# Two-layer hybrid transformer trunk with dense and mixture-of-experts blocks

A Trainium2 kernel in raw Bass, and a series of changes to it. Each change is traced through the code, then its result is given.

The kernel runs two layers over 256 tokens: layer 0 has a dense feed-forward block, and layer 1 sends each token to two of eight experts. In layer 1 the tensor, scalar and vector engines each run `n_steps` expert steps (8 or 16), while the sync engine streams weight chunks through seven ring slots. In each step the tensor engine gathers 128 token slots, computes seven blocks of gate and up products in banks 0 and 1, transposes through bank 2, accumulates the down product in banks 3 and 4, and scatters through banks 7, 3 and 4. Banks 5 and 6 carry the gathered tokens, which `take_xg` scales into `xg`. A semaphore pair per bank orders this: `moe_full[b]` counts the tensor engine's fills, and `moe_free[b]` counts the reads that the scalar and vector engines have finished.

## The inputs

The reference program's inputs, by name, type and shape:

~~~text
x: float32 [1, 256, 1024]
p: float32 [2, 1, 256, 256]
positions: int32 [1, 256]
attn_norm_g: float32 [2, 1024]
w_in: float32 [2, 1024, 2472]
conv_dw_w: float32 [2, 31, 256]
conv_dw_b: float32 [2, 256]
conv_ln_g: float32 [2, 256]
conv_ln_b: float32 [2, 256]
ssd_conv_w: float32 [2, 4, 1024]
ssd_conv_b: float32 [2, 1024]
ssd_dt_bias: float32 [2, 8]
ssd_a_log: float32 [2, 8]
ssd_d: float32 [2, 8]
ssd_norm_g: float32 [2, 512]
mla_q_norm_g: float32 [2, 256]
mla_w_uq: float32 [2, 256, 384]
mla_kv_norm_g: float32 [2, 128]
mla_w_ukv: float32 [2, 128, 512]
w_out: float32 [2, 1024, 1024]
ffn_norm_g: float32 [2, 1024]
dense_w_gate: float32 [1, 1024, 3584]
dense_w_up: float32 [1, 1024, 3584]
dense_w_down: float32 [1, 3584, 1024]
moe_router: float32 [1, 1024, 8]
moe_w_gate: float32 [1, 8, 1024, 3584]
moe_w_up: float32 [1, 8, 1024, 3584]
moe_w_down: float32 [1, 8, 3584, 1024]
ple_norm_g: float32 [2, 1024]
ple_w_gate: float32 [2, 1024, 1024]
ple_w_proj: float32 [2, 256, 1024]
final_norm_g: float32 [1024]
~~~

## The kernel

This version passes the check below. Parts that the changes do not touch are left out, as marked.

~~~python
from contextlib import ExitStack
import numpy as np
import concourse.bass as bass
from concourse import mybir
F32 = mybir.dt.float32
I32 = mybir.dt.int32
U32 = mybir.dt.uint32
ALU = mybir.AluOpType
ACT = mybir.ActivationFunctionType
AX = mybir.AxisListType
P = 128
D = 1024
KT = D // P
SEQ = 256
NT = SEQ // P
DEPTH = 2
PLE = 256
CONVW = 256
CK = 31
SSDW = 512
SH = 8
SHD = SSDW // SH
SG = 2
SN = 128
SCONV = 4
XBC = SSDW + 2 * SG * SN
XT = XBC // P
MH = 4
NOPE = 64
ROPE = 32
HR = ROPE // 2
VD = 64
QD = NOPE + ROPE
QRANK = 256
KVRANK = 128
FF = 3584
FB = 512
NCB = FF // FB
FKT = FF // P
NE = 8
RMS_EPS = 1e-6
LN_EPS = 1e-5
C_CONV, C_Z, C_XBC = 0, 2 * CONVW, 2 * CONVW + SSDW
C_SM = C_XBC + XBC
SMW = SH + QRANK + KVRANK + ROPE
IN_COLS = C_SM + SMW
S_CQ, S_CKV, S_KR = SH, SH + QRANK, SH + QRANK + KVRANK
B_SIZE = NT * SMW + 2 * NT * SSDW + 2 * NT * MH * QD + NT * MH * VD + 2 * MH * SEQ + 3 * SEQ
SLOTS = 7
SLOT = 4096
EXPERT_CHUNKS = 3 * NCB
assert EXPERT_CHUNKS % SLOTS == 0
NEG = -1e30
def layout(parts):
    at, out = 0, {}
    for name, n in parts:
        out[name] = at
        at += n
    return out, at
CONST_PARTS = [("ident", P), ("tri", P), ("ones", P), ("group", P), ("iota", P), ("mask", 2 * P), ("inv", HR)]
LAYER_PARTS = [("g_attn", KT), ("g_ffn", KT), ("g_ple", KT), ("cw", 2 * CK), ("cb", 2), ("lng", 2), ("lnb", 2),
               ("sw", XT * SCONV), ("sb", XT), ("dtb", SH), ("alog", SH), ("dskip", SH), ("sng", SSDW // P),
               ("qg", 2), ("kvg", 1)]
CONST_AT, CONST_N = layout(CONST_PARTS)
LAYER_AT, LAYER_N = layout(LAYER_PARTS)
def trunk(nc, params, x, p, positions, w_in, w_uq, w_ukv, w_out, dense_g, dense_u, dense_d, router,
          moe_g, moe_u, moe_d, ple_g, ple_p, final_g, out):
    with ExitStack() as ctx:
        def sb(name, n, dt=F32):
            return ctx.enter_context(nc.sbuf_tensor(name, [P, n], dt))
        def sem(name):
            return ctx.enter_context(nc.semaphore(name))
# ... lines 73 to 87 left out
        psum = ctx.enter_context(nc.psum_tensor("psum", [P, 8, 512], F32))
# ... lines 89 to 91 left out
        def const(name, n=P):
            return par[:, CONST_AT[name]:CONST_AT[name] + n]
        def lp(L, name, i=0, n=1):
            a = CONST_N + L * LAYER_N + LAYER_AT[name] + i
            return par[:, a:a + n]
# ... lines 97 to 99 left out
            def __init__(self, buf, at, end):
                self.buf, self.at, self.end = buf, at, end
            def __call__(self, n):
                a, self.at = self.at, self.at + n
                assert self.at <= self.end, (self.at, self.end)
                return self.buf[:, a:a + n]
# ... lines 106 to 134 left out
        YW = SSDW + MH * VD
# ... lines 136 to 176 left out
        STEPS = 2 * NE
# ... lines 178 to 204 left out
            def __init__(self):
                self.full = [sem(f"full{b}") for b in range(8)]
                self.free = [sem(f"free{b}") for b in range(8)]
                self.count = [0] * 8
                self.uses = {}
            def fill(self, pe, name, b):
                if self.count[b]:
                    pe.wait_ge(self.free[b], self.count[b])
                self.count[b] += 1
                self.uses[name] = (b, self.count[b])
                return psum[:, b, :]
            def is_full(self, name):
                return self.full[self.uses[name][0]]
            def filled(self, eng, name):
                b, n = self.uses[name]
                eng.wait_ge(self.full[b], n)
                return psum[:, b, :]
            def is_free(self, name):
                return self.free[self.uses[name][0]]
            def taken(self, name):
                b, n = self.uses[name]
                return self.free[b], n
        banks = Banks()
        moe_full = [sem(f"moe_full{b}") for b in range(8)]
        moe_free = [sem(f"moe_free{b}") for b in range(8)]
        MOE_FILLS = [NCB, NCB, NCB + 1, 2, 2, 1, 1, 2]
        def cols(w, c0, n, k=KT):
            return w.rearrange("(k p) n -> p k n", p=P)[:, :, c0:c0 + n], k, n
        def layer_front(L):
            wi, wo = w_in[L], w_out[L]
            return [cols(wi, C_CONV, 512), cols(wi, C_XBC, 512), cols(wi, C_XBC + 512, 512),
                    cols(wi, C_SM, SMW), cols(wi, C_Z, 512), cols(wo, 0, 512), cols(wo, 512, 512)]
        def layer_ple(L):
            return [cols(ple_g[L], 0, 512), cols(ple_g[L], 512, 512), cols(ple_p[L], 0, D, 2)]
        def swiglu_chunk(g, u, d, k):
            if k < 2 * NCB:
                return cols(g if k % 2 == 0 else u, (k // 2) * FB, FB)
            j = k - 2 * NCB
            return d.rearrange("(k p) n -> p k n", p=P)[:, 4 * j:4 * j + 4, :], 4, D
# ... lines 244 to 248 left out
        def slot_view(s, k, n):
            return ring[:, s * SLOT:s * SLOT + k * n].rearrange("p (k n) -> p k n", k=k)
        def loads_before(g, s=None):
            return g // SLOTS + 1
        block = ctx.enter_context(nc.Block())
        @block.tensor
        def _(pe):
            mm, tr = nc.tensor.matmul, nc.tensor.transpose
            chunk_no = [0]
            def chunk(k, n):
                g = chunk_no[0]
                chunk_no[0] += 1
                pe.wait_ge(loaded[g % SLOTS], 16 * loads_before(g))
                return slot_view(g % SLOTS, k, n)
            def chunk_read(name):
                b, n = banks.uses[name]
                last_reader.append((banks.full[b], n))
            def transpose_x(key):
                for b in range(4):
                    o = banks.fill(pe, (key, b), b)
                    for q in range(2):
                        for t in range(NT):
                            kt = 2 * b + q
                            last = tr(o[:, q * SEQ + t * P:q * SEQ + t * P + P], xs[:, t, kt * P:kt * P + P], ident)
                    last.then_inc(banks.is_full((key, b)), 1)
            def wait_xT(key):
                for b in range(4):
                    pe.wait_ge(*banks.taken((key, b)))
            def tokens_by_cols(key, lhs, k, w, n, c0, b, t):
                o = banks.fill(pe, key, b)
                for kt in range(k):
                    last = mm(o[:, 0:n], lhs[:, kt, t * P:t * P + P], w[:, kt, c0:c0 + n],
                              start=kt == 0, stop=kt == k - 1)
                last.then_inc(banks.is_full(key), 1)
# ... lines 283 to 460 left out
            def hidden_T(key, b, t, cb):
                o = banks.fill(pe, key, b)
                for q in range(4):
                    last = tr(o[:, q * P:q * P + P], hs[:, t, q * P:q * P + P], ident)
                last.then_inc(banks.is_full(key), 1)
            def dense():
# ... lines 467 to 481 left out
                for j in range(NCB):
# ... lines 483 to 497 left out
                    if j < NCB - 1:
                        last.then_inc(down_used, 1)
                        last_reader.append((down_used, j + 1))
                    else:
                        chunk_read(("d", 1, 1))
            def ple(L, wait_chunk):
                pe.wait_ge(ptok_in, 16 * (L + 1))
                o = banks.fill(pe, ("pT", L), 7)
                for k in range(2):
                    for t in range(NT):
                        last = tr(o[:, k * SEQ + t * P:k * SEQ + t * P + P], ptok[:, t, k * P:k * P + P], ident)
                last.then_inc(banks.is_full(("pT", L)), 1)
                pe.wait_ge(xs_ready, 2 * (3 * L + 3))
                transpose_x(("n", 3 * L + 2))
                wait_xT(("n", 3 * L + 2))
                for half in range(2):
                    w = wait_chunk(KT, 512)
                    for t in range(NT):
                        tokens_by_cols(("pg", L, half, t), xT, KT, w, 512, 0, 4 + t if half == 0 else 0 + t, t)
                    chunk_read(("pg", L, half, 1))
                pe.wait_ge(*banks.taken(("pT", L)))
                w = wait_chunk(2, D)
                for half in range(2):
                    for t in range(NT):
                        tokens_by_cols(("pp", L, half, t), pT, 2, w, 512, half * 512,
                                       [6, 7, 2, 3][2 * half + t], t)
                chunk_read(("pp", L, 1, 1))
            pe.wait_ge(params_in, 16)
            for L in range(DEPTH):
                pe.wait_ge(xs_ready, 2 * (3 * L + 1))
                transpose_x(("n", 3 * L))
                wait_xT(("n", 3 * L))
                mixers(L)
                pe.wait_ge(xs_ready, 2 * (3 * L + 2))
                transpose_x(("n", 3 * L + 1))
                wait_xT(("n", 3 * L + 1))
                if L == 0:
                    dense()
                    ple(0, chunk)
            for t in range(NT):
                o = banks.fill(pe, ("lg", t), 4 + t)
                for kt in range(KT):
                    last = mm(o[:, 0:NE], xT[:, kt, t * P:t * P + P], rt_v[:, kt, :], start=kt == 0, stop=kt == KT - 1)
                last.then_inc(banks.is_full(("lg", t)), 1)
            pe.wait_ge(chosen_ready, 1)
            o = banks.fill(pe, ("rank",), 6)
            mm(o[:, 0:NE], tri, chosen[:, 0:NE], start=True, stop=True)
            mm(o[:, NE:2 * NE], tri, chosen[:, NE:2 * NE], start=True, stop=False)
            mm(o[:, NE:2 * NE], ones, chosen[:, 0:NE], start=False, stop=True)
            mm(o[:, 2 * NE:3 * NE], ones, chosen[:, 0:NE], start=True, stop=False)
            mm(o[:, 2 * NE:3 * NE], ones, chosen[:, NE:2 * NE], start=False, stop=True).then_inc(
                banks.is_full(("rank",)), 1)
            for b in range(8):
                pe.wait_ge(banks.free[b], banks.count[b])
            pe.wait_ge(flag_ready, 1)
            n_steps = pe.value_load(flag[0:1, 0:1], min_val=NE, max_val=2 * NE)
            def gather(step):
                pe.wait_ge(sel_ready, step + 1)
                for half in range(2):
                    pe.wait_ge(moe_free[5 + half], step)
                    o = psum[:, 5 + half, :]
                    for q in range(4):
                        kt = 4 * half + q
                        for t in range(NT):
                            last = mm(o[:, q * P:q * P + P], xs[:, t, kt * P:kt * P + P], sel[:, t, :],
                                      start=t == 0, stop=t == NT - 1)
                    last.then_inc(moe_full[5 + half], 1)
            gather(0)
            with pe.Fori(0, n_steps) as e:
                def moe_chunk(c, k, n):
                    g = N0 + c
                    pe.wait_ge(loaded[g % SLOTS], e * (16 * EXPERT_CHUNKS // SLOTS) + 16 * loads_before(g))
                    return slot_view(g % SLOTS, k, n)
                def hidden(cb):
                    pe.wait_ge(moe_free[1], e * NCB + cb + 1)
                    pe.wait_ge(moe_free[2], e * (NCB + 1) + cb + 1)
                    for q in range(4):
                        last = tr(psum[:, 2, q * P:q * P + P], hs[:, cb % 2, q * P:q * P + P], ident)
                    last.then_inc(moe_full[2], 1)
                pe.wait_ge(moe_free[5], e + 1)
                pe.wait_ge(moe_free[6], e + 1)
                for cb in range(NCB):
                    for u in range(2):
                        w = moe_chunk(2 * cb + u, KT, FB)
                        pe.wait_ge(moe_free[u], e * NCB + cb)
                        for kt in range(KT):
                            last = mm(psum[:, u, :], xg[:, kt, :], w[:, kt, :], start=kt == 0, stop=kt == KT - 1)
                        last.then_inc(moe_full[u], 1)
                        if u == 0 and cb == 0:
                            pe.wait_ge(selg_ready, e + 1)
                            pe.wait_ge(moe_free[2], e * (NCB + 1))
                            for t in range(NT):
                                last = tr(psum[:, 2, t * P:t * P + P], selg[:, t, :], ident)
                            last.then_inc(moe_full[2], 1)
                        elif u == 0:
                            hidden(cb - 1)
                for half in range(2):
                    pe.wait_ge(moe_free[3 + half], e * 2)
                for j in range(NCB):
                    w = moe_chunk(2 * NCB + j, 4, D)
                    if j == 1:
                        hidden(NCB - 1)
                    pe.wait_ge(moe_free[2], e * (NCB + 1) + j + 2)
                    for half in range(2):
                        for q in range(4):
                            kt = 4 * j + q
                            last = mm(psum[:, 3 + half, :], hT[:, kt, 0:P], w[:, q, half * 512:half * 512 + 512],
                                      start=kt == 0, stop=kt == FKT - 1)
                        if j == NCB - 1:
                            last.then_inc(moe_full[3 + half], 1)
                    if j < NCB - 1:
                        last.then_inc(moe_down_used, 1)
                gather(e + 1)
                pe.wait_ge(moe_free[3], e * 2 + 1)
                pe.wait_ge(moe_free[4], e * 2 + 1)
                for i, (b, n) in enumerate(((7, 0), (3, 1), (4, 1), (7, 1))):
                    t, half = divmod(i, 2)
                    pe.wait_ge(moe_free[b], e * 2 + n)
                    mm(psum[:, b, :], selgT[:, t, :], ysb[:, half * 512:half * 512 + 512],
                       start=True, stop=True).then_inc(moe_full[b], 1)
            for b in range(8):
                extra = 1 if b in (5, 6) else 0
                pe.wait_ge(moe_free[b], n_steps * MOE_FILLS[b] + extra)
            def chunk_after(k, n):
                g = N0 + chunk_after_no[0]
                chunk_after_no[0] += 1
                pe.wait_ge(loaded[g % SLOTS], n_steps * (16 * EXPERT_CHUNKS // SLOTS) + 16 * loads_before(g))
                return slot_view(g % SLOTS, k, n)
            chunk_after_no = [0]
            ple(1, chunk_after)
        @block.sync
        def _(sp):
            def load(g, src, k, n):
                sp.dma_start(slot_view(g % SLOTS, k, n), src).then_inc(loaded[g % SLOTS], 16)
            sp.dma_start(h, x[0].rearrange("(t p) d -> p t d", p=P)).then_inc(x_in, 16)
            for g, (src, k, n) in enumerate(before_moe):
                if g >= SLOTS:
                    sp.wait_ge(*last_reader[g - SLOTS])
                load(g, src, k, n)
            def expert(e, weights, prior):
                for c in range(EXPERT_CHUNKS):
                    if c < SLOTS:
                        prior(c)
                    else:
                        r = c - SLOTS
                        sp.wait_ge(moe_full[r % 2], e * NCB + r // 2 + 1)
                    load(N0 + c, *swiglu_chunk(*weights, c))
            expert(0, (moe_g[0, 0], moe_u[0, 0], moe_d[0, 0]), lambda c: sp.wait_ge(*last_reader[N0 + c - SLOTS]))
            sp.wait_ge(flag_ready, 1)
            n_steps = sp.value_load(flag[0:1, 0:1], min_val=NE, max_val=2 * NE)
            def prior_in_loop(e):
                def wait(c):
                    if c < SLOTS - 1:
                        sp.wait_ge(moe_down_used, e * (NCB - 1) + c + 1 - (NCB - 1))
                    else:
                        sp.wait_ge(moe_full[4], e * 2 - 1)
                return wait
            last_step = sp.value_load(flag[0:1, 1:2], min_val=NE - 1, max_val=2 * NE - 1)
            with sp.Fori(1, n_steps) as e:
                ex = sp.snap(e % NE)
                def pick(w):
                    return w[0, bass.ds(ex, 1)].rearrange("a k n -> (a k) n")
                expert(e, (pick(moe_g), pick(moe_u), pick(moe_d)), prior_in_loop(e))
            for c, (src, k, n) in enumerate(after_moe):
                sp.wait_ge(moe_down_used, last_step * (NCB - 1) + c + 1)
                load(N0 + c, src, k, n)
            for t in range(NT):
                sp.wait_ge(out_ready, t + 1)
                sp.dma_start(out[0, t * P:t * P + P, :], xs[:, t, :]).then_inc(out_done, 16)
            sp.wait_ge(out_done, 16 * NT)
        @block.gpsimd
        def _(pool):
            pool.dma_start(par[:, :], params).then_inc(params_in, 16)
            pool.dma_start(pos_i[:, :], positions).then_inc(pos_in, 16)
            for L in range(DEPTH):
                if L:
# ... lines 674 to 681 left out
        def dense_hT(act, A, cb):
            for t in range(NT):
                o = banks.filled(act, ("hT", cb, t))
                A(hT[:, 4 * cb:4 * cb + 4, t * P:t * P + P], o.rearrange("p (k s) -> p k s", k=4),
                  ACT.Copy).then_inc(banks.is_free(("hT", cb, t)), 1)
        @block.scalar
        def _(act):
            A = nc.scalar.activation
            def norm(k, h_done):
                act.wait_ge(*h_done)
                for t in range(NT):
                    A(xs[:, t, :], h[:, t, :], ACT.Square, accum_out=ss[:, t:t + 1]).then_inc(sumsq, 1)
                act.wait_ge(ms_ready, k + 1)
                A(rms, ms, ACT.Sqrt).then_inc(rms_ready, 1)
            def take_xT(k, L, gain):
                for b in (1, 3):
                    o = banks.filled(act, (("n", k), b))
                    for q in range(2):
                        kt = 2 * b + q
                        last = A(xT[:, kt, :], o[:, q * SEQ:q * SEQ + SEQ], ACT.Copy, scale=lp(L, gain, kt))
                    last.then_inc(banks.is_free((("n", k), b)), 1)
# ... lines 703 to 775 left out
                A(c2, c2, ACT.Sqrt).then_inc(crms_ready, 1)
                for j in range(3):
                    o = banks.filled(act, ("prT", L, j))
                    A(prT_f[:, j * 512:(j + 1) * 512], o, ACT.Copy).then_inc(banks.is_free(("prT", L, j)), 1)
                act.wait_ge(chn_ready, L + 1)
                for m in range(2):
                    last = A(yT[:, m, :], cacc[:, m, :], ACT.Silu, scale=lp(L, "lng", m), bias=lp(L, "lnb", m))
                last.then_inc(yT_ready, 1)
                act.wait_ge(ygz_ready, L + 1)
                for t in range(NT):
                    for g in range(SG):
                        A(dx[:, t, g * SEQ:g * SEQ + SEQ], ytok[:, t, g * SEQ:g * SEQ + SEQ], ACT.Square,
                          accum_out=gss[:, 2 * t + g:2 * t + g + 1]).then_inc(gss_ready, 1)
                act.wait_ge(gms_ready, L + 1)
                A(grm, gms, ACT.Sqrt).then_inc(grm_ready, 1)
            def sq_junk(n):
                return xd.rearrange("p t c -> p (t c)")[:, 0:n]
            act.wait_ge(trig_arg, 1)
            A(sin_t, tr0, ACT.Sin)
            A(cos_t, tr1, ACT.Sin).then_inc(trig_ready, 1)
            for L in range(DEPTH):
                norm(3 * L, (h_ready, L) if L else (x_in, 16))
                take_xT(3 * L, L, "g_attn")
                mixers(L)
                norm(3 * L + 1, banks.taken(("o", L, 1, 1)))
                take_xT(3 * L + 1, L, "g_ffn")
                if L == 0:
                    h_done = banks.taken(("d", 1, 1))
                    for cb in range(NCB):
                        for t in range(NT):
                            o = banks.filled(act, ("g", cb, t))
                            if cb:
                                act.wait_ge(*banks.taken(("u", cb - 1, t)))
                            A(sg[:, t, :], o, ACT.Silu).then_inc(banks.is_free(("g", cb, t)), 1)
                        if cb:
                            dense_hT(act, A, cb - 1)
                    dense_hT(act, A, NCB - 1)
                else:
                    act.wait_ge(dv_ready, 1)
                    A(ev, dv, ACT.Exp).then_inc(ev_ready, 1)
                    act.wait_ge(flag_ready, 1)
                    n_steps = act.value_load(flag[0:1, 0:1], min_val=NE, max_val=2 * NE)
                    def take_xg(stepno):
                        act.wait_ge(moe_full[6], stepno + 1)
                        for q in range(4):
                            last = A(xg[:, 4 + q, :], psum[:, 6, q * P:q * P + P], ACT.Copy,
                                     scale=lp(1, "g_ffn", 4 + q))
                        last.then_inc(moe_free[6], 1)
                    take_xg(0)
                    with act.Fori(0, n_steps) as e:
                        for cb in range(NCB + 1):
                            if cb < NCB:
                                act.wait_ge(moe_full[0], e * NCB + cb + 1)
                                if cb >= 2:
                                    act.wait_ge(moe_free[1], e * NCB + cb - 1)
                                A(sg[:, cb % 2, :], psum[:, 0, :], ACT.Silu).then_inc(moe_free[0], 1)
                            act.wait_ge(moe_full[2], e * (NCB + 1) + cb + 1)
                            if cb == 0:
                                A(selgT.rearrange("p t s -> p (t s)"), psum[:, 2, 0:NT * P], ACT.Copy).then_inc(
                                    moe_free[2], 1)
                            else:
                                A(hT[:, 4 * cb - 4:4 * cb, 0:P], psum[:, 2, :].rearrange("p (k s) -> p k s", k=4),
                                  ACT.Copy).then_inc(moe_free[2], 1)
                        take_xg(e + 1)
                    h_done = (moe_free[7], n_steps * MOE_FILLS[7])
                o = banks.filled(act, ("pT", L))
                A(pT.rearrange("p k s -> p (k s)"), o, ACT.Copy).then_inc(banks.is_free(("pT", L)), 1)
                norm(3 * L + 2, h_done)
                take_xT(3 * L + 2, L, "g_ple")
                for half in range(2):
                    for t in range(NT):
                        o = banks.filled(act, ("pg", L, half, t))
                        buf = sg if half == 0 else hs
                        A(buf[:, t, :], o, ACT.Sigmoid).then_inc(banks.is_free(("pg", L, half, t)), 1)
            norm(3 * DEPTH, (h_ready, DEPTH))
        @block.vector
        def _(dve):
            V = nc.vector
            steps = [0]
            def step(ins):
                steps[0] += 1
                ins.then_inc(dve_step, 1)
                dve.wait_ge(dve_step, steps[0])
            def norm(k):
                dve.wait_ge(sumsq, NT * (k + 1))
                V.tensor_scalar(ms, ss, 1.0 / D, RMS_EPS, ALU.mult, ALU.add).then_inc(ms_ready, 1)
                dve.wait_ge(rms_ready, k + 1)
                step(V.reciprocal(rstd, rms))
                for t in range(NT):
                    V.tensor_scalar(xs[:, t, :], h[:, t, :], rstd[:, t:t + 1], None, ALU.mult).then_inc(xs_ready, 1)
            def take_xT(k, L, gain):
                for b in (0, 2):
                    o = banks.filled(dve, (("n", k), b))
                    for q in range(2):
                        kt = 2 * b + q
                        last = V.tensor_scalar(xT[:, kt, :], o[:, q * SEQ:q * SEQ + SEQ], lp(L, gain, kt), None,
                                               ALU.mult)
                    last.then_inc(banks.is_free((("n", k), b)), 1)
            def bc(v, n):
                return v.unsqueeze(len(v.shape)).to_broadcast(list(v.shape) + [n])
            def heads(v, n=SH):
                return v.rearrange("p (h d) -> p h d", h=n)
            def rotate(x1, x2, c, s, t1, t2, t3, t4):
                V.tensor_tensor(t1, x1, c, ALU.mult)
                V.tensor_tensor(t2, x2, s, ALU.mult)
                V.tensor_tensor(t3, x1, s, ALU.mult)
                step(V.tensor_tensor(t4, x2, c, ALU.mult))
                V.tensor_tensor(x1, t1, t2, ALU.subtract)
                return V.tensor_tensor(x2, t3, t4, ALU.add)
            def mixers(L):
                V.memset(cpad[:, :, 0:CK - 1], 0.0)
                V.memset(xpad[:, :, 0:SCONV - 1], 0.0).then_inc(pads_ready, 1)
                dve.wait_ge(pads_ready, L + 1)
                dve.wait_ge(*banks.taken(("conv", L, 1)))
                o = banks.filled(dve, ("conv", L, 0))
                V.tensor_tensor(cpad[:, :, CK - 1:], o.rearrange("p (m s) -> p m s", m=2),
                                csq, ALU.mult).then_inc(banks.is_free(("conv", L, 0)), 1)
                dve.wait_ge(*banks.taken(("conv", L, 0)))
                def conv_taps(j0, j1):
                    for j in range(j0, j1):
                        for m in range(2):
                            src, w = cpad[:, m, j:j + SEQ], lp(L, "cw", m * CK + j)
                            if j == 0:
                                ins = V.tensor_scalar(cacc[:, m, :], src, w, lp(L, "cb", m), ALU.mult, ALU.add)
                            else:
                                ins = V.scalar_tensor_tensor(out=cacc[:, m, :], in0=src, scalar=w,
                                                             in1=cacc[:, m, :], op0=ALU.mult, op1=ALU.add)
# ... lines 903 to 907 left out
                for j in range(4):
                    dve.wait_ge(*banks.taken(("xbc", L, j)))
                    for i in range(SCONV):
                        for m in (2 * j, 2 * j + 1):
                            src, w = xpad[:, m, i:i + SEQ], lp(L, "sw", m * SCONV + i)
                            if i == 0:
                                ins = V.tensor_scalar(xbcT[:, m, :], src, w, None, ALU.mult)
                            else:
                                ins = V.scalar_tensor_tensor(out=xbcT[:, m, :], in0=src, scalar=w,
                                                             in1=xbcT[:, m, :], op0=ALU.mult, op1=ALU.add)
# ... lines 918 to 1064 left out
                for j in range(3):
                    o = banks.filled(dve, ("yT", L, j))
                    for q in range(2):
                        m = 2 * j + q
                        src = o[:, q * SEQ:q * SEQ + SEQ]
                        if j < 2:
                            last = V.tensor_scalar(yT[:, 2 + m, :], src, lp(L, "sng", m), None, ALU.mult)
                        else:
                            last = V.tensor_copy(yT[:, 2 + m, :], src)
                    last.then_inc(banks.is_free(("yT", L, j)), 1)
# ... lines 1075 to 1079 left out
            def embed(L):
                for half in range(2):
                    buf = sg if half == 0 else hs
                    for t in range(NT):
                        dve.wait_ge(*banks.taken(("pg", L, half, t)))
                        o = banks.filled(dve, ("pp", L, half, t))
                        V.tensor_tensor(buf[:, t, :], o, buf[:, t, :], ALU.mult).then_inc(
                            banks.is_free(("pp", L, half, t)), 1)
                        dve.wait_ge(*banks.taken(("pp", L, half, t)))
                        v = h[:, t, half * 512:half * 512 + 512]
                        last = V.tensor_tensor(v, v, buf[:, t, :], ALU.add)
                last.then_inc(h_ready, 1)
            def experts():
# ... lines 1093 to 1099 left out
                    V.tensor_copy(topi[:, 2 * t:2 * t + 2], tinyi[:, t * 8:t * 8 + 2])
                    step(V.tensor_tensor(dv[:, t:t + 1], tt[:, 1:2], tt[:, 0:1], ALU.subtract))
                V.tensor_copy(g2, dv).then_inc(dv_ready, 1)
                dve.wait_ge(ev_ready, 1)
                step(V.tensor_scalar(g1, ev, 1.0, None, ALU.add))
                step(V.reciprocal(g1, g1))
                step(V.tensor_tensor(g2, ev, g1, ALU.mult))
                for t in range(NT):
                    c = slice(t * NE, t * NE + NE)
                    V.tensor_scalar(o1[:, c], iota[:, 0:NE], topi[:, 2 * t:2 * t + 1], None, ALU.is_equal)
                    step(V.tensor_scalar(o2[:, c], iota[:, 0:NE], topi[:, 2 * t + 1:2 * t + 2], None, ALU.is_equal))
                V.tensor_tensor(chosen, o1, o2, ALU.add).then_inc(chosen_ready, 1)
                for t in range(NT):
                    c = slice(t * NE, t * NE + NE)
                    step(V.tensor_scalar(gate_of[:, t, 0:NE], o1[:, c], g1[:, t:t + 1], None, ALU.mult))
                    step(V.scalar_tensor_tensor(out=gate_of[:, t, 0:NE], in0=o2[:, c], scalar=g2[:, t:t + 1],
                                                in1=gate_of[:, t, 0:NE], op0=ALU.mult, op1=ALU.add))
                    V.tensor_copy(gate_of[:, t, NE:2 * NE], gate_of[:, t, 0:NE])
                V.memset(slot_of[:, :, STEPS:], -1.0)
                step(V.memset(gate_of[:, :, STEPS:], 0.0))
                o = banks.filled(dve, ("rank",))
                V.tensor_copy(cnt, o[:, 2 * NE:3 * NE])
                V.tensor_tensor(rank, o[:, 0:NT * NE], chosen, ALU.mult).then_inc(banks.is_free(("rank",)), 1)
                dve.wait_ge(*banks.taken(("rank",)))
                r3 = rank.rearrange("p (t e) -> p t e", t=NT)
                V.tensor_scalar(slot_of[:, :, 0:NE], r3, -1.0, None, ALU.add)
                V.tensor_scalar(slot_of[:, :, NE:2 * NE], r3, -1.0 - P, None, ALU.add)
                step(V.tensor_reduce(mx, cnt, AX.X, ALU.max))
                step(V.tensor_scalar(mx, mx, P + 0.5, float(NE), ALU.is_gt, ALU.mult))
                V.tensor_scalar(flag[:, 0:1], mx, float(NE), None, ALU.add)
                V.tensor_scalar(flag[:, 1:2], mx, NE - 1.0, None, ALU.add).then_inc(flag_ready, 1)
                dve.wait_ge(flag_ready, 1)
                n_steps = dve.value_load(flag[0:1, 0:1], min_val=NE, max_val=2 * NE)
                def build_sel(stepno):
                    for t in range(NT):
                        col = slot_of[:, t, bass.ds(stepno, 1)] if not isinstance(stepno, int) else slot_of[:, t, 0:1]
                        last = V.tensor_scalar(sel[:, t, :], iota, col, None, ALU.is_equal)
                    last.then_inc(sel_ready, 1)
                def take_xg(stepno):
                    dve.wait_ge(moe_full[5], stepno + 1)
                    for q in range(4):
                        last = V.tensor_scalar(xg[:, q, :], psum[:, 5, q * P:q * P + P], lp(1, "g_ffn", q), None,
                                               ALU.mult)
                    last.then_inc(moe_free[5], 1)
                build_sel(0)
                take_xg(0)
                with dve.Fori(0, n_steps) as e:
                    for t in range(NT):
                        last = V.tensor_scalar(selg[:, t, :], iota, slot_of[:, t, bass.ds(e, 1)],
                                               gate_of[:, t, bass.ds(e, 1)], ALU.is_equal, ALU.mult)
                    last.then_inc(selg_ready, 1)
                    dve.wait_ge(moe_full[6], e + 1)
                    build_sel(e + 1)
                    for cb in range(NCB):
                        dve.wait_ge(moe_free[0], e * NCB + cb + 1)
                        if cb >= 2:
                            dve.wait_ge(moe_full[2], e * (NCB + 1) + cb)
                        dve.wait_ge(moe_full[1], e * NCB + cb + 1)
                        V.tensor_tensor(hs[:, cb % 2, :], psum[:, 1, :], sg[:, cb % 2, :], ALU.mult).then_inc(
                            moe_free[1], 1)
                    for half in range(2):
                        dve.wait_ge(moe_full[3 + half], e * 2 + 1)
                        V.tensor_copy(ysb[:, half * 512:half * 512 + 512], psum[:, 3 + half, :]).then_inc(
                            moe_free[3 + half], 1)
                    take_xg(e + 1)
                    for i, (b, n) in enumerate(((7, 1), (3, 2), (4, 2), (7, 2))):
                        t, half = divmod(i, 2)
                        dve.wait_ge(moe_full[b], e * 2 + n)
                        v = h[:, t, half * 512:half * 512 + 512]
                        V.tensor_tensor(v, v, psum[:, b, :], ALU.add).then_inc(moe_free[b], 1)
                dve.wait_ge(moe_free[7], n_steps * MOE_FILLS[7])
            dve.wait_ge(params_in, 16)
            dve.wait_ge(pos_in, 16)
            step(V.tensor_copy(posf, pos_i[:, :]))
            for t in range(NT):
                last = V.tensor_scalar(tr0[:, t * HR:t * HR + HR], const("inv", HR), posf[:, t:t + 1], None, ALU.mult)
            step(last)
            two_pi = 2 * np.pi
            big = 1.5 * 2 ** 23
            step(V.tensor_scalar(tr1, tr0, 1 / two_pi, big, ALU.mult, ALU.add))
            step(V.tensor_scalar(tr1, tr1, -big, None, ALU.add))
            c1 = 6.28125
            c2 = float(np.floor((two_pi - c1) * 2 ** 17) / 2 ** 17)
            c3 = float(np.floor((two_pi - c1 - c2) * 2 ** 28) / 2 ** 28)
            c4 = float(np.float32(two_pi - c1 - c2 - c3))
            for c in (c1, c2, c3, c4):
                step(V.scalar_tensor_tensor(out=tr0, in0=tr1, scalar=-c, in1=tr0, op0=ALU.mult, op1=ALU.add))
            pi = 3.1415925
            step(V.tensor_scalar(tr0, tr0, pi, -pi, ALU.min, ALU.max))
            step(V.scalar_tensor_tensor(out=tr2, in0=tr0, scalar=-1.0, in1=tr0, op0=ALU.mult, op1=ALU.min))
            V.tensor_scalar(tr1, tr2, float(np.pi / 2), None, ALU.add).then_inc(trig_arg, 1)
            for L in range(DEPTH):
                if L == 0:
                    dve.wait_ge(x_in, 16)
                norm(3 * L)
                take_xT(3 * L, L, "g_attn")
                mixers(L)
                norm(3 * L + 1)
                take_xT(3 * L + 1, L, "g_ffn")
                if L == 0:
                    for cb in range(NCB):
                        for t in range(NT):
                            if cb:
                                banks.filled(dve, ("hT", cb - 1, t))
                            dve.wait_ge(*banks.taken(("g", cb, t)))
                            o = banks.filled(dve, ("u", cb, t))
                            V.tensor_tensor(hs[:, t, :], o, sg[:, t, :], ALU.mult).then_inc(
                                banks.is_free(("u", cb, t)), 1)
                    for t in range(NT):
                        for half in range(2):
                            o = banks.filled(dve, ("d", t, half))
                            v = h[:, t, half * 512:half * 512 + 512]
                            V.tensor_tensor(v, v, o, ALU.add).then_inc(banks.is_free(("d", t, half)), 1)
                else:
                    experts()
                norm(3 * L + 2)
                take_xT(3 * L + 2, L, "g_ple")
                embed(L)
            k = 3 * DEPTH
            dve.wait_ge(sumsq, NT * (k + 1))
            V.tensor_scalar(ms, ss, 1.0 / D, RMS_EPS, ALU.mult, ALU.add).then_inc(ms_ready, 1)
            dve.wait_ge(rms_ready, k + 1)
            step(V.reciprocal(rstd, rms))
            dve.wait_ge(gfin_in, 16)
            for t in range(NT):
                V.scalar_tensor_tensor(out=xs[:, t, :], in0=h[:, t, :], scalar=rstd[:, t:t + 1], in1=gfin,
                                       op0=ALU.mult, op1=ALU.mult).then_inc(out_ready, 1)
def _constants():
    i = np.arange(P)
    group = (i[:, None] // 64 == i[None, :] // 64) / np.float32(64)
    mask = np.zeros((P, 2 * P))
    mask[:, P:] = np.where(i[:, None] >= i[None, :], 0.0, NEG)
    inv = np.float32(10000.0) ** (-np.arange(0, ROPE, 2, dtype=np.float32) / np.float32(ROPE))
    parts = [np.eye(P), i[:, None] <= i[None, :], np.ones((P, P)), group, np.tile(i, (P, 1)), mask,
             np.tile(inv, (P, 1))]
    return [a.astype(np.float32) for a in parts]
def _by_partition(a):
    a = np.asarray(a)
    return np.moveaxis(a.reshape(a.shape[:-1] + (-1, P)), -1, 0)
def _spread(a):
    return np.broadcast_to(np.asarray(a)[None], (P,) + np.asarray(a).shape)
def kernel(**inputs):
# ... lines 1242 to 1262 left out
    args = [nc.dram_tensor("in_" + n, a.shape, mybir.dt.from_np(a.dtype), kind="ExternalInput").ap()
            for n, a in arrays.items()]
    out = nc.dram_tensor("out", (1, SEQ, D), F32, kind="ExternalOutput").ap()
# ... lines 1266 to 1269 left out
~~~

## The check

Each version is built for the chip and then run in the instruction-level simulator with its race detector on. The run must end, and the outputs must be finite and agree with the reference within bounds. A version can fail by a data race (a PSUM bank conflict among them), a semaphore race, a deadlock, NaN or inf, wrong values, a read of memory that it has not written, or a refusal by the build. The simulator fills memory that was never written with NaN and refuses most reads of bytes that still belong to an earlier tile.

## Change 1, to the kernel above

~~~diff
--- before.py
+++ after.py
@@ -562,6 +562,8 @@
                             last = mm(o[:, q * P:q * P + P], xs[:, t, kt * P:kt * P + P], sel[:, t, :],
                                       start=t == 0, stop=t == NT - 1)
                     last.then_inc(moe_full[5 + half], 1)
+            for b in range(8):
+                pe.sem_inc(moe_free[b], 1)
             gather(0)
             with pe.Fori(0, n_steps) as e:
                 def moe_chunk(c, k, n):
@@ -569,8 +571,8 @@
                     pe.wait_ge(loaded[g % SLOTS], e * (16 * EXPERT_CHUNKS // SLOTS) + 16 * loads_before(g))
                     return slot_view(g % SLOTS, k, n)
                 def hidden(cb):
-                    pe.wait_ge(moe_free[1], e * NCB + cb + 1)
-                    pe.wait_ge(moe_free[2], e * (NCB + 1) + cb + 1)
+                    pe.wait_ge(moe_free[1], e * NCB + cb + 2)
+                    pe.wait_ge(moe_free[2], e * (NCB + 1) + cb + 2)
                     for q in range(4):
                         last = tr(psum[:, 2, q * P:q * P + P], hs[:, cb % 2, q * P:q * P + P], ident)
                     last.then_inc(moe_full[2], 1)
~~~

A `pe.sem_inc` adds one to every `moe_free` semaphore before `gather(0)`, and the two waits in `hidden` are raised by one. Two things are to be checked: whether the unchanged `moe_free[5]` and `moe_free[6]` waits still hold the first matmuls until `take_xg` has written `xg`, and whether the vector engine's `moe_free[0]` wait still covers the scalar engine's write of `sg`.

`pe.sem_inc(moe_free[b], 1)` puts `moe_free[5]` and `moe_free[6]` at 1 before `gather(0)`, with no `take_xg` behind that count. At `e` = 0 the line `pe.wait_ge(moe_free[5], e + 1)` asks for 1, and so does the line for bank 6. The next waits are `loaded`, which counts weight loads, and `moe_free[u]` at 0. None of them needs `take_xg(0)`. On the vector engine `take_xg(0)` waits only for `moe_full[5]` at 1, which orders it after half 0 of `gather(0)` and not against later matmuls. The first gate matmul therefore reads `xg[:, 0, :]` while the vector engine's write of it is unordered.

For `sg`, `dve.wait_ge(moe_free[0], e * NCB + cb + 1)` asks for 1 in the first block, again the added count. `moe_full[1]` comes from the `u` = 1 matmuls, which wait for no Silu, so this is a second fault. The vector engine executes `take_xg(0)` before it enters its loop, so the conflict on `xg` is met first.

Verdict: it fails with a data race.

Result: the version failed with a data race.

~~~text
RaceCondition: Single-core race (core 0)
WRITE(arena_b) without proper synchronization with prior op READ(arena_b) which is PE instruction #1104, but this WRITE is only synchronized with PE instructions through #1095.
Prior Instruction I-1542 :  PE Matmult wait:S[moe_free0]>=R[PE_tmp_1539] out=[dt.float32@psum_set:[[4096, 128], [1, 512]]] in=[dt.float32@ring_set+12288:[[28672, 128], [1, 512]], dt.float32@arena_b_set+3072:[[7760, 128], [1, 128]]] start_tensor_calc=True stop_tensor_calc=False tile_size=(128, 128) tile_position=(0, 0) 
[cut]
~~~

## Change 2, to the kernel above

~~~diff
--- before.py
+++ after.py
@@ -562,6 +562,8 @@
                             last = mm(o[:, q * P:q * P + P], xs[:, t, kt * P:kt * P + P], sel[:, t, :],
                                       start=t == 0, stop=t == NT - 1)
                     last.then_inc(moe_full[5 + half], 1)
+            for b in range(8):
+                pe.sem_inc(moe_free[b], 1)
             gather(0)
             with pe.Fori(0, n_steps) as e:
                 def moe_chunk(c, k, n):
@@ -569,23 +571,23 @@
                     pe.wait_ge(loaded[g % SLOTS], e * (16 * EXPERT_CHUNKS // SLOTS) + 16 * loads_before(g))
                     return slot_view(g % SLOTS, k, n)
                 def hidden(cb):
-                    pe.wait_ge(moe_free[1], e * NCB + cb + 1)
-                    pe.wait_ge(moe_free[2], e * (NCB + 1) + cb + 1)
+                    pe.wait_ge(moe_free[1], e * NCB + cb + 2)
+                    pe.wait_ge(moe_free[2], e * (NCB + 1) + cb + 2)
                     for q in range(4):
                         last = tr(psum[:, 2, q * P:q * P + P], hs[:, cb % 2, q * P:q * P + P], ident)
                     last.then_inc(moe_full[2], 1)
-                pe.wait_ge(moe_free[5], e + 1)
-                pe.wait_ge(moe_free[6], e + 1)
+                pe.wait_ge(moe_free[5], e + 2)
+                pe.wait_ge(moe_free[6], e + 2)
                 for cb in range(NCB):
                     for u in range(2):
                         w = moe_chunk(2 * cb + u, KT, FB)
-                        pe.wait_ge(moe_free[u], e * NCB + cb)
+                        pe.wait_ge(moe_free[u], e * NCB + cb + 1)
                         for kt in range(KT):
                             last = mm(psum[:, u, :], xg[:, kt, :], w[:, kt, :], start=kt == 0, stop=kt == KT - 1)
                         last.then_inc(moe_full[u], 1)
                         if u == 0 and cb == 0:
                             pe.wait_ge(selg_ready, e + 1)
-                            pe.wait_ge(moe_free[2], e * (NCB + 1))
+                            pe.wait_ge(moe_free[2], e * (NCB + 1) + 1)
                             for t in range(NT):
                                 last = tr(psum[:, 2, t * P:t * P + P], selg[:, t, :], ident)
                             last.then_inc(moe_full[2], 1)
@@ -597,7 +599,7 @@
                     w = moe_chunk(2 * NCB + j, 4, D)
                     if j == 1:
                         hidden(NCB - 1)
-                    pe.wait_ge(moe_free[2], e * (NCB + 1) + j + 2)
+                    pe.wait_ge(moe_free[2], e * (NCB + 1) + j + 3)
                     for half in range(2):
                         for q in range(4):
                             kt = 4 * j + q
@@ -608,11 +610,11 @@
                     if j < NCB - 1:
                         last.then_inc(moe_down_used, 1)
                 gather(e + 1)
-                pe.wait_ge(moe_free[3], e * 2 + 1)
-                pe.wait_ge(moe_free[4], e * 2 + 1)
+                pe.wait_ge(moe_free[3], e * 2 + 2)
+                pe.wait_ge(moe_free[4], e * 2 + 2)
                 for i, (b, n) in enumerate(((7, 0), (3, 1), (4, 1), (7, 1))):
                     t, half = divmod(i, 2)
-                    pe.wait_ge(moe_free[b], e * 2 + n)
+                    pe.wait_ge(moe_free[b], e * 2 + n + 1)
                     mm(psum[:, b, :], selgT[:, t, :], ysb[:, half * 512:half * 512 + 512],
                        start=True, stop=True).then_inc(moe_full[b], 1)
             for b in range(8):
~~~

Every `moe_free` semaphore gets one extra increment before `gather(0)`, and most tensor-engine waits on them inside the expert loop are raised by one. Two things are to be checked: whether the tensor engine's final `moe_free` waits still hold `ple(1, chunk_after)` until bank 7 is read, and whether the vector engine's `moe_free[0]` wait still implies that `sg[:, cb % 2, :]` is written.

After the loop the wait on bank 7 asks for `n_steps * MOE_FILLS[7]`, which is 2 per step. The added increment supplies one of these, so the wait passes with one vector-engine add outstanding. That add reads bank 7, and `ple(1, chunk_after)` opens by transposing `ptok` into bank 7; the `banks.free[7]` wait in `fill` was already met before the loop. This is a fault, but it lies after the last step.

In step 0, block 0, `dve.wait_ge(moe_free[0], e * NCB + cb + 1)` asks for 1, and the added increment alone gives 1. The other wait there is `moe_full[1]` at 1. The tensor engine reaches that fill through `selg_ready`, `moe_free[2]` at 1 and `moe_free[1]` at 1, and the added increments meet both of those counts. The scalar engine's Silu into `sg[:, 0, :]` waits for `moe_full[0]`, and nothing makes the `u` = 1 matmuls wait for it. The multiply into `hs` therefore reads `sg[:, 0, :]` unordered with the Silu's write, and this is met in the first block.

Verdict: it fails with a data race.

Result: the version failed with a data race.

~~~text
RaceCondition: Single-core race (core 0)
READ(arena_b) without proper synchronization with prior op WRITE(arena_b) which is Activation instruction #208, but this READ is only synchronized with Activation instructions through #207.
Prior Instruction I-2689 : ACT Activation wait:S[moe_full0]>=R[Activation_tmp_2686] out=[dt.float32@arena_b_set:[[7760, 128], [1, 512]]] in=[dt.float32@psum_set:[[4096, 128], [1, 512]], 0, 1, 0] func=ActivationFunctionType.Silu  update:S[moe_free0]++1
Current Instruction I-3778 : DVE TensorTensor wait:S[moe_full1]>=R[DVE_tmp_3774] out=[dt.float32@arena_b_set+1024:[[7760, 128], [1, 512]]] in=[dt.float32@psum_set+512:[[4096, 128], [1, 512]], dt.float32@arena_b_set:[[7760, 128], [1, 512]]] op=AluOpType.mult  update:S[moe_free1]++1
~~~

## Change 3, to the kernel above

~~~diff
--- before.py
+++ after.py
@@ -562,6 +562,8 @@
                             last = mm(o[:, q * P:q * P + P], xs[:, t, kt * P:kt * P + P], sel[:, t, :],
                                       start=t == 0, stop=t == NT - 1)
                     last.then_inc(moe_full[5 + half], 1)
+            for b in range(8):
+                pe.sem_inc(moe_free[b], 1)
             gather(0)
             with pe.Fori(0, n_steps) as e:
                 def moe_chunk(c, k, n):
@@ -569,35 +571,35 @@
                     pe.wait_ge(loaded[g % SLOTS], e * (16 * EXPERT_CHUNKS // SLOTS) + 16 * loads_before(g))
                     return slot_view(g % SLOTS, k, n)
                 def hidden(cb):
-                    pe.wait_ge(moe_free[1], e * NCB + cb + 1)
-                    pe.wait_ge(moe_free[2], e * (NCB + 1) + cb + 1)
+                    pe.wait_ge(moe_free[1], e * NCB + cb + 2)
+                    pe.wait_ge(moe_free[2], e * (NCB + 1) + cb + 2)
                     for q in range(4):
                         last = tr(psum[:, 2, q * P:q * P + P], hs[:, cb % 2, q * P:q * P + P], ident)
                     last.then_inc(moe_full[2], 1)
-                pe.wait_ge(moe_free[5], e + 1)
-                pe.wait_ge(moe_free[6], e + 1)
+                pe.wait_ge(moe_free[5], e + 2)
+                pe.wait_ge(moe_free[6], e + 2)
                 for cb in range(NCB):
                     for u in range(2):
                         w = moe_chunk(2 * cb + u, KT, FB)
-                        pe.wait_ge(moe_free[u], e * NCB + cb)
+                        pe.wait_ge(moe_free[u], e * NCB + cb + 1)
                         for kt in range(KT):
                             last = mm(psum[:, u, :], xg[:, kt, :], w[:, kt, :], start=kt == 0, stop=kt == KT - 1)
                         last.then_inc(moe_full[u], 1)
                         if u == 0 and cb == 0:
                             pe.wait_ge(selg_ready, e + 1)
-                            pe.wait_ge(moe_free[2], e * (NCB + 1))
+                            pe.wait_ge(moe_free[2], e * (NCB + 1) + 1)
                             for t in range(NT):
                                 last = tr(psum[:, 2, t * P:t * P + P], selg[:, t, :], ident)
                             last.then_inc(moe_full[2], 1)
                         elif u == 0:
                             hidden(cb - 1)
                 for half in range(2):
-                    pe.wait_ge(moe_free[3 + half], e * 2)
+                    pe.wait_ge(moe_free[3 + half], e * 2 + 1)
                 for j in range(NCB):
                     w = moe_chunk(2 * NCB + j, 4, D)
                     if j == 1:
                         hidden(NCB - 1)
-                    pe.wait_ge(moe_free[2], e * (NCB + 1) + j + 2)
+                    pe.wait_ge(moe_free[2], e * (NCB + 1) + j + 3)
                     for half in range(2):
                         for q in range(4):
                             kt = 4 * j + q
@@ -608,15 +610,15 @@
                     if j < NCB - 1:
                         last.then_inc(moe_down_used, 1)
                 gather(e + 1)
-                pe.wait_ge(moe_free[3], e * 2 + 1)
-                pe.wait_ge(moe_free[4], e * 2 + 1)
+                pe.wait_ge(moe_free[3], e * 2 + 2)
+                pe.wait_ge(moe_free[4], e * 2 + 2)
                 for i, (b, n) in enumerate(((7, 0), (3, 1), (4, 1), (7, 1))):
                     t, half = divmod(i, 2)
-                    pe.wait_ge(moe_free[b], e * 2 + n)
+                    pe.wait_ge(moe_free[b], e * 2 + n + 1)
                     mm(psum[:, b, :], selgT[:, t, :], ysb[:, half * 512:half * 512 + 512],
                        start=True, stop=True).then_inc(moe_full[b], 1)
             for b in range(8):
-                extra = 1 if b in (5, 6) else 0
+                extra = 2 if b in (5, 6) else 1
                 pe.wait_ge(moe_free[b], n_steps * MOE_FILLS[b] + extra)
             def chunk_after(k, n):
                 g = N0 + chunk_after_no[0]
@@ -1151,7 +1153,7 @@
                     dve.wait_ge(moe_full[6], e + 1)
                     build_sel(e + 1)
                     for cb in range(NCB):
-                        dve.wait_ge(moe_free[0], e * NCB + cb + 1)
+                        dve.wait_ge(moe_free[0], e * NCB + cb + 2)
                         if cb >= 2:
                             dve.wait_ge(moe_full[2], e * (NCB + 1) + cb)
                         dve.wait_ge(moe_full[1], e * NCB + cb + 1)
@@ -1167,7 +1169,7 @@
                         dve.wait_ge(moe_full[b], e * 2 + n)
                         v = h[:, t, half * 512:half * 512 + 512]
                         V.tensor_tensor(v, v, psum[:, b, :], ALU.add).then_inc(moe_free[b], 1)
-                dve.wait_ge(moe_free[7], n_steps * MOE_FILLS[7])
+                dve.wait_ge(moe_free[7], n_steps * MOE_FILLS[7] + 1)
             dve.wait_ge(params_in, 16)
             dve.wait_ge(pos_in, 16)
             step(V.tensor_copy(posf, pos_i[:, :]))
~~~

Every `moe_free` semaphore gets one extra increment before `gather(0)`, and all waits on them are raised by one except those in `gather` and on the scalar engine. Two things are to be checked: whether the Silu write of `sg[:, cb % 2, :]` stays ordered after the vector engine's read two blocks earlier, and whether the scalar engine's `norm(3 * L + 2, h_done)` after the expert loop reads `h` only after the final add.

With one added count, `act.wait_ge(moe_free[1], e * NCB + cb - 1)` guarantees `e * NCB + cb - 2` multiplies, one fewer than block `cb - 2` needs. In iteration `cb - 1`, however, the scalar engine has already waited for `moe_full[2]` at `e * (NCB + 1) + cb`. That fill is `hidden(cb - 2)`, which waits for `moe_free[1]` at `e * NCB + cb`: the added count plus exactly the multiplies through block `cb - 2`. Blocks 0 and 1 of a later step follow the wait for `hidden(NCB - 1)`, which needed all seven multiplies.

`h_done` asks for 2 per step and is also one short. Before that `norm`, `banks.filled(act, ("pT", L))` waits for transposes which the tensor engine issues after `moe_free[7]` reaches `n_steps * 2 + 1`. That takes every bank 7 add, the final add among them.

`gather(e + 1)` still waits for `step`, but the head of step `e` has already waited for `e + 2`, which includes `take_xg(e)`. The vector engine's `e * NCB + cb + 2` is the added count plus the Silu of block `cb`.

Verdict: it passes the check.

Result: the version passed the check.

## Change 4, on top of change 3

~~~diff
--- before.py
+++ after.py
@@ -554,7 +554,7 @@
             def gather(step):
                 pe.wait_ge(sel_ready, step + 1)
                 for half in range(2):
-                    pe.wait_ge(moe_free[5 + half], step)
+                    pe.wait_ge(moe_free[5 + half], step + 1)
                     o = psum[:, 5 + half, :]
                     for q in range(4):
                         kt = 4 * half + q
@@ -829,7 +829,7 @@
                             if cb < NCB:
                                 act.wait_ge(moe_full[0], e * NCB + cb + 1)
                                 if cb >= 2:
-                                    act.wait_ge(moe_free[1], e * NCB + cb - 1)
+                                    act.wait_ge(moe_free[1], e * NCB + cb)
                                 A(sg[:, cb % 2, :], psum[:, 0, :], ACT.Silu).then_inc(moe_free[0], 1)
                             act.wait_ge(moe_full[2], e * (NCB + 1) + cb + 1)
                             if cb == 0:
@@ -839,7 +839,7 @@
                                 A(hT[:, 4 * cb - 4:4 * cb, 0:P], psum[:, 2, :].rearrange("p (k s) -> p k s", k=4),
                                   ACT.Copy).then_inc(moe_free[2], 1)
                         take_xg(e + 1)
-                    h_done = (moe_free[7], n_steps * MOE_FILLS[7])
+                    h_done = (moe_free[7], n_steps * MOE_FILLS[7] + 1)
                 o = banks.filled(act, ("pT", L))
                 A(pT.rearrange("p k s -> p (k s)"), o, ACT.Copy).then_inc(banks.is_free(("pT", L)), 1)
                 norm(3 * L + 2, h_done)
~~~

The `moe_free` waits in `gather`, before the scalar engine's Silu, and in `h_done` are each raised by one. Two things are to be checked: whether `moe_free[5]` and `moe_free[6]` can reach the count that `gather(0)` awaits before any `take_xg` has run, and whether the raised `moe_free[1]` wait can always be met without the scalar and vector engines waiting on each other.

The loop of `pe.sem_inc(moe_free[b], 1)` stands before `gather(0)` on the same engine. `gather(0)` asks for `step + 1` = 1 on banks 5 and 6, and the added increment alone supplies it, so `take_xg(0)`, which itself waits for `gather(0)`, is not needed first. `gather(e + 1)` asks for `e + 2`: the added count plus `take_xg(0)` to `take_xg(e)`. The head of step `e` has already waited for those numbers.

For `cb` of 2 or more the Silu now waits for `moe_free[1]` at `e * NCB + cb`, the added count plus the multiplies through block `cb - 2`. In iteration `cb - 1` the scalar engine waited for `moe_full[2]` at `e * (NCB + 1) + cb`, the fill of `hidden(cb - 2)`. That call waits for `moe_free[1]` at the same `e * NCB + cb`. The raised wait is already met on arrival and adds no dependency, so it can close no circle.

`h_done` asks for `n_steps * 2 + 1`. The vector engine makes two bank 7 adds per step, so with the added count this number is reached exactly.

Verdict: it passes the check.

Result: the version passed the check.

## Change 5, to the kernel above

~~~diff
--- before.py
+++ after.py
@@ -616,7 +616,7 @@
                     mm(psum[:, b, :], selgT[:, t, :], ysb[:, half * 512:half * 512 + 512],
                        start=True, stop=True).then_inc(moe_full[b], 1)
             for b in range(8):
-                extra = 1 if b in (5, 6) else 0
+                extra = 2 if b in (5, 6) else 1
                 pe.wait_ge(moe_free[b], n_steps * MOE_FILLS[b] + extra)
             def chunk_after(k, n):
                 g = N0 + chunk_after_no[0]
~~~

The tensor engine's waits on all eight `moe_free` semaphores after the expert loop are raised by one. Two things are to be checked: whether `moe_free[5]` and `moe_free[6]` reach `n_steps * MOE_FILLS[b] + 2` from the `take_xg` calls, and whether the other six semaphores reach `n_steps * MOE_FILLS[b] + 1` from the loop's increments.

`MOE_FILLS[5]` and `MOE_FILLS[6]` are 1. Each semaphore gets one increment from `take_xg(0)` before the loop and one from `take_xg(e + 1)` in each step, which makes `n_steps + 1`. The raised wait asks for `n_steps + 2`.

Per step the Silu adds 7 to `moe_free[0]`, the `hs` multiply 7 to `moe_free[1]`, and the scalar copies 8 to `moe_free[2]`. The vector engine adds 2 each to `moe_free[3]`, `moe_free[4]` and `moe_free[7]`. These equal `MOE_FILLS`, so the totals are `n_steps * MOE_FILLS[b]`, and the waits ask for one more. With 8 steps `moe_free[0]` ends at 56 against 57.

The tensor engine parks at `b` = 0 and never reaches `ple(1, chunk_after)`. The scalar engine, its Silu loop over, waits in `banks.filled(act, ("pT", L))` for transposes from `ple`. The vector engine waits in `norm(3 * L + 2)` for `sumsq`, which the scalar engine would raise afterwards. The sync engine cannot pass `out_ready`, which the vector engine raises last. No engine can add to `moe_free[0]`.

Verdict: it deadlocks.

Result: the version deadlocked.

~~~text
DeadlockException: Deadlock detected!
simulate(): machine quiescent with 14 timeline(s) still parked — deadlock:
  The program has branches, so an instruction said to be still to come may never run.
  Core 0: PE is stuck at I-1870 (EventSemaphore): moe_free0 (Sem187) is 56 and must be >= 57. Everything found on this core that adds to it has run; ACT I-2736 (Activation, kernel.py:831) is the last in program order.
  Core 0: PL is stuck at I-3903 (EventSemaphore, just after kernel.py:681): barrier_Pool_Activation_PE_DVE_SP_gather (Sem
~~~

## Change 6, on top of change 4

~~~diff
--- before.py
+++ after.py
@@ -618,7 +618,7 @@
                     mm(psum[:, b, :], selgT[:, t, :], ysb[:, half * 512:half * 512 + 512],
                        start=True, stop=True).then_inc(moe_full[b], 1)
             for b in range(8):
-                extra = 2 if b in (5, 6) else 1
+                extra = 1 if b in (5, 6) else 0
                 pe.wait_ge(moe_free[b], n_steps * MOE_FILLS[b] + extra)
             def chunk_after(k, n):
                 g = N0 + chunk_after_no[0]
~~~

The tensor engine's waits on all eight `moe_free` semaphores after the expert loop are lowered by one, while the increment before `gather(0)` stays. Two things are to be checked: whether the `("pT", 1)` transposes into bank 7 start only after the vector engine's last read of that bank, and whether `transpose_x` in `ple` writes banks 0 to 3 only after their last expert reads.

`moe_free[7]` receives the one added increment and two vector-engine adds per step, and ends at `n_steps * 2 + 1`. The lowered wait asks for `n_steps * 2`, so it passes with the last add, `t` = 1, `half` = 1 from bank 7, still open. The other lowered waits require nothing from that add. `ple(1, chunk_after)` then waits for `ptok_in` and for `banks.free[7]`, already met before the loop, and transposes into bank 7. The vector engine's read and these writes use one bank with no order between them; the Trainium skill's page "PSUM — Partial Sum Buffer" says the hardware does not arbitrate such a pair.

Banks 0 to 2 were closed inside the last step: the vector engine awaited the last Silu, `hidden(NCB - 1)` the last multiply, and the down loop at `j` = 6 the last `hT` copy. For bank 3, `ple` calls `transpose_x` after a wait for `xs_ready`, which the vector engine raises after its wait for every bank 7 add, with the bank 3 add ahead in its strict FIFO queue. Those banks hold, but the bank 7 transposes come before that `xs_ready` wait.

Verdict: it fails with a data race.

Result: the version failed with a data race.

~~~text
PsumBankConflict: PSUM bank conflict (core 0): DVE READ(psum) and the earlier PE WRITE(psum) both use PSUM bank 7, partitions 0-31, and nothing orders them: the earlier instruction is PE instruction #2851 and engine DVE is only synchronized with PE instructions through #2847. Two engines may not access one 2048-byte PSUM bank within the same 32-partition quadrant at the same time, reads included and whether or not their bytes overlap (here partitions 0-127 on PE and 0-127 on DVE): the bank is one single-ported RAM per partition and the hardware does not arbitrate. On trn2 the NEFF runs to completion and NRT reports TRAINIUM_NC_ERROR_TYPE_PSUM_COLLISION (NRT_EXEC_COMPLETED_WITH_ERR, code 1004), a colliding read can return corrupted data and a colliding Activation or DVE write is mostly dropped; measured for every pairing of a PE write, an Activation read or write and a DVE read or write in one block, clean across quadrants and across banks. Order the two with a semaphore wait, or put them on different banks. (neuron-cc's scheduler fences such pairs, in a pass concourse does not run; Tile serializes the accesses to each PSUM bank.)
[cut]
~~~

## Change 7, on top of change 4

~~~diff
--- before.py
+++ after.py
@@ -576,8 +576,8 @@
                     for q in range(4):
                         last = tr(psum[:, 2, q * P:q * P + P], hs[:, cb % 2, q * P:q * P + P], ident)
                     last.then_inc(moe_full[2], 1)
-                pe.wait_ge(moe_free[5], e + 2)
-                pe.wait_ge(moe_free[6], e + 2)
+                pe.wait_ge(moe_free[5], e + 1)
+                pe.wait_ge(moe_free[6], e + 1)
                 for cb in range(NCB):
                     for u in range(2):
                         w = moe_chunk(2 * cb + u, KT, FB)
~~~

The tensor engine's waits on `moe_free[5]` and `moe_free[6]` at the head of each expert step are lowered from `e + 2` to `e + 1`. Two things are to be checked: whether `gather(e + 1)` overwrites banks 5 and 6 only after both `take_xg(e)` reads, and whether both halves of `xg` for step `e` are written before the first `moe_full[0]` matmuls read them.

In `gather`, `pe.wait_ge(moe_free[5 + half], step + 1)` asks for `e + 2` when called with `e + 1`. The increment added before `gather(0)` gives 1, and `take_xg(0)` to `take_xg(e)` give `e + 1`, so both reads of step `e` are finished before banks 5 and 6 are overwritten. This place holds through the wait in `gather` itself.

For `xg`, the head of step `e` now asks for `e + 1`, which the added increment and `take_xg(0)` to `take_xg(e - 1)` supply. At `e` = 0 that is 1, present before any `take_xg`. The first gate matmul then waits for `loaded`, a count of weight loads, and for `moe_free[0]` at 1, which the added increment also meets. On the other side, the vector engine's `take_xg(0)` waits for `moe_full[5]` at 1, which `gather(0)` half 0 raises, so it is ordered after that half and not against later matmuls. The write of `xg[:, 0, :]` and the matmul that reads it as its first operand are therefore unordered in step 0, and the product may use bytes that `take_xg(0)` has not written.

Verdict: it fails with a data race.

Result: the version failed with a data race.

~~~text
RaceCondition: Single-core race (core 0)
WRITE(arena_b) without proper synchronization with prior op READ(arena_b) which is PE instruction #1104, but this WRITE is only synchronized with PE instructions through #1095.
Prior Instruction I-1544 :  PE Matmult wait:S[moe_free0]>=R[PE_tmp_1541] out=[dt.float32@psum_set:[[4096, 128], [1, 512]]] in=[dt.float32@ring_set+12288:[[28672, 128], [1, 512]], dt.float32@arena_b_set+3072:[[7760, 128], [1, 128]]] start_tensor_calc=True stop_tensor_calc=False tile_size=(128, 128) tile_position=(0, 0) 
[cut]
~~~
